# A change to a kernel

A Trainium2 kernel in raw Bass. Each change is traced through the code before it is run; then its result is given, and at the end why.

## The inputs

From the reference program:

~~~python
D_MODEL = 2048
BATCH = 1
SEQ = 256
DEPTH = 1
MIX_WIDTH = D_MODEL
GROUP_WIDTH = MIX_WIDTH // 4
HEAD_DIM = 128
N_HEADS_PER_MIXER = GROUP_WIDTH // HEAD_DIM
CHUNK = 128
SHORT_CONV = 3
CONFORMER_CONV = 31
POOL_WINDOWS = (2, 4, 8, 16)
POOL_GROUP = GROUP_WIDTH // len(POOL_WINDOWS)
D_FF = ((8 * D_MODEL // 3 + 255) // 256) * 256
PLE_DIM = 256
EPS = 1e-6
A_COLS = 2 * GROUP_WIDTH
B_COLS = 3 * GROUP_WIDTH
C_COLS = 2 * GROUP_WIDTH
D_COLS = GROUP_WIDTH
IN_COLS = A_COLS + B_COLS + C_COLS + D_COLS
N_MIXERS = 4
N_SWA = (DEPTH + 3) // N_MIXERS
N_RWKV = (DEPTH + 2) // N_MIXERS
N_MLSTM = (DEPTH + 1) // N_MIXERS
N_FOX = DEPTH // N_MIXERS
SWA_HEAD_DIM = 64
SWA_HEADS = D_MODEL // SWA_HEAD_DIM
SWA_KV_HEADS = SWA_HEADS // 8
SWA_GROUP = SWA_HEADS // SWA_KV_HEADS
SWA_WIDTH = SWA_HEADS * SWA_HEAD_DIM
SWA_KV_WIDTH = SWA_KV_HEADS * SWA_HEAD_DIM
SWA_IN = 2 * SWA_WIDTH + 2 * SWA_KV_WIDTH
SWA_WINDOW = 128
SWA_BLOCK = 128
REL_BUCKETS = 32
RWKV_N_MIX = 6
def setup_inputs(seed=0):
    out = dict(first_inputs(seed))
    for name, value in second_inputs(seed + 1).items():
        if name != "x":
            out[name + "_2"] = value
    return out
def setup_inputs(seed=0):
    import zlib
    import numpy as np
    out = dict(_drawn_inputs(seed))
    spreads = {}
    factors = {'sgu_ln_g': 5.931,
     'sgu_ln_b': 8.0,
     'sgu_b': 4.144,
     'cf_conv_b': 4.358,
     'cf_ln_g': 3.477,
     'cf_ln_b': 8.0,
     'norm_ple_g': 7.846,
     'rel_bias_2': 2.821,
     'swa_norm_2': 4.48,
     'swa_q_gain_2': 8.0,
     'swa_k_gain_2': 8.0,
     'swa_sinks_2': 32.509}
    for name, (base, spread) in spreads.items():
        noise = np.random.default_rng([zlib.crc32(name.encode()), seed]).standard_normal(out[name].shape)
        drawn = base * np.exp(spread * noise) if base else spread * noise
        out[name] = __import__('jax').numpy.asarray(drawn.astype(out[name].dtype))
    for name, factor in factors.items():
        out[name] = (out[name] * factor).astype(out[name].dtype)
    return out
~~~

## The kernel

This version passes the check below. Parts that the changes do not touch are left out, as marked.

~~~python
import numpy as np
from contextlib import ExitStack
import concourse.bass as bass
import concourse.mybir as mybir
F32 = mybir.dt.float32
F32R = mybir.dt.float32r
ALU = mybir.AluOpType
ACT = mybir.ActivationFunctionType
AX = mybir.AxisListType.X
P = 128
D = 2048
S = 256
T = S // P
CW = 512
NG = D // CW
KT = D // P
CK = 2
EPS = 1e-6
RAW = 8
SPL = 4
TAPS = 31
WINDOWS = (2, 4, 8, 16)
HD = 64
HG = 8
MASKED = -1e30
IN_ORDER = (6, 5, 2, 4, 3, 7, 1, 0)
U_G, U_A, U_H, U_CG, U_BG, U_D, U_V, U_U = range(8)
OUT_ROWS = (4, 6, 12, 14, 0, 2, 8, 10)
SWA_ORDER = (4, 0, 1, 2, 3, 5, 6, 7, 8)
UNITS = [(8, e) for e in "adadaaaa"]
UNITS += [(1, "a")] * 4
UNITS += [(8, "d")] * 4
FFN_UNIT = len(UNITS)
# ... lines 34 to 37 left out
PLE_UNIT = len(UNITS)
UNITS += [(8, "a")] * 4
SWA_UNIT = len(UNITS)
UNITS += [(8, "a")] * 9
SO_UNIT = len(UNITS)
UNITS += [(8, "d")] * 4
START = [sum(n for n, _ in UNITS[:u]) for u in range(len(UNITS) + 1)]
PROJ_UNIT, OUT_UNIT = 8, 12
HALVES = "d" + "xx" * 4 + "d" + "dx" + "aa" + "aa" + "dd" + "aa" + "xx" + "dd" + "aa" + "xx"
H_MIX, H_X, H_VEC, H_INIT, H_HC, H_SC, H_BG, H_PZ, H_PO, H_CB, H_CN, H_OA = 0, 1, 9, 10, 12, 14, 16, 18, 20, 22, 24, 26
H_FFN = len(HALVES)
HALVES += "xx" * 4
H_HID = len(HALVES)
HALVES += "xx" * 11
H_PLE = len(HALVES)
HALVES += "xx" * 4
H_SWA = len(HALVES)
HALVES += "xx" * 4
H_K = len(HALVES)
HALVES += "aa"
H_Q, H_PT, H_PV, H_OG = {}, {}, {}, {}
# ... lines 59 to 64 left out
    H_PT[q, 0] = len(HALVES); HALVES += "aa"
    H_PV[q, 0] = len(HALVES); HALVES += "d"
    H_PT[q, 1] = len(HALVES); HALVES += "aa"
# ... lines 68 to 72 left out
    H_PT[q, 2] = len(HALVES); HALVES += "aa"
# ... lines 74 to 76 left out
ROUNDS = ((0, 0, 8, 1), (1, 0, 4, 2), (1, 4, 4, 2))
BUSY = (35, 40, 47, 56, 57, 60, 61, 62, 63)
class Lap:
    def __init__(self, oct=0, a=0, d=0, h=0):
        self.oct, self.a, self.d, self.h = oct, a, d, h
    @classmethod
    def at(cls, r, j=0):
        return cls(12 * r + 2 * j, 4 * r + j, 8 * r + j, 8 * r + 2 * j)
ONCE = Lap()
# ... lines 86 to 98 left out
def pool_counts():
    return np.array([[min(t + 1, w) for w in WINDOWS for t in range(16)]], np.float32)
def build(nc, x, p, norm_mix_g, w_in, sgu_ln_g, sgu_ln_b, sgu_w, sgu_b, sc_conv_w, cf_conv_w,
# ... lines 102 to 104 left out
    def rows(w):
        return w.rearrange("l (k p) n -> p (l k) n", p=P)
    win_v, wout_v, wg_v, wu_v, wd_v = map(rows, (w_in, w_out, w_gate, w_up, w_down))
    wpg_v, wpp_v, swi_v, swo_v = map(rows, (w_ple_gate, w_ple_proj, swa_w_in, swa_w_out))
    x_v = x.rearrange("b (t p) n -> p (b t) n", p=P)
    out_v = out.rearrange("b (t p) n -> p (b t) n", p=P)
    with ExitStack() as ctx:
        def sb(name, shape, dt=F32):
            return ctx.enter_context(nc.sbuf_tensor(name, shape, dt))
        def bank(name):
            return ctx.enter_context(nc.psum_tensor(name, [P, 512], F32))
        def sem(name):
            return ctx.enter_context(nc.semaphore(name))
# ... lines 118 to 120 left out
        yh, yl = sb("yh", [P, KT, S], F32R), sb("yl", [P, KT, S], F32R)
        hh, hl = sb("hh", [P, KT, S], F32R), sb("hl", [P, KT, S], F32R)
        resid = sb("resid", [P, T, D])
        wide = sb("wide", [P, T, D])
        big = sb("big", [P, D])
        tile = [sb(f"tile{i}", [P, 1024]) for i in range(8)]
        def tok(i):
            return tile[i][:].rearrange("p (t n) -> p t n", t=T)
        def feat(i):
            return tile[i][:].rearrange("p (k n) -> p k n", k=4)
        conv_term = wide[:, 0, 3 * CW:4 * CW].rearrange("p (i n) -> p i n", i=2)
        ident = sb("ident", [P, P])
        flip = sb("flip", [P, P])
        vec = sb("vec", [P, 114])
        cw = sb("cw", [P, TAPS * 4])
        gfs = sb("gfs", [P, KT])
        gqk = sb("gqk", [P, 1])
        sinks = sb("sinks", [P, 32])
        rcount = sb("rcount", [P, 4, 16])
        first16 = sb("first16", [P, 4, 16])
        minus_half = sb("minus_half", [P, 16])
        ssq = sb("ssq", [P, 4, T, NG])
        ssq_x1 = sb("ssq_x1", [P, T])
        ms = sb("ms", [P, 12, 16])
        eps_ms = sb("eps_ms", [P, 12, 16])
# ... lines 146 to 156 left out
        V_MIX, V_FFN, V_PLE, V_FIN, V_SWA = 0, 16, 32, 48, 64
        V_CB, V_LG, V_LB, V_SC, V_PS, V_SB, V_Q, V_K = 80, 84, 88, 92, 104, 108, 112, 113
        R_X, R_SGU, R_CONF, R_FFN, R_PLE, R_FIN, R_SWA, R_K, R_Q = range(9)
        acc = [[bank(f"acc{i}{t}") for t in range(T)] for i in range(2)]
        tp = [bank(f"tp{i}") for i in range(2)]
        sp = [bank(f"sp{i}") for i in range(2)]
        x_in = [sem(f"x_in{c}") for c in range(8)]
        mix_in = sem("mix_in")
# ... lines 165 to 175 left out
        feat_hi = sem("feat_hi")
        consts = sem("consts")
        masked = sem("masked")
        prod = sem("prod")
# ... lines 180 to 184 left out
        conv = sem("conv")
        conv_terms = sem("conv_terms")
        conv_pool = sem("conv_pool")
        mix_hi = sem("mix_hi")
        mix_ready = sem("mix_ready")
        bias_psum = sem("bias_psum")
        bias_sb = sem("bias_sb")
        sgu_ready = sem("sgu_ready")
        sgu_sum = sem("sgu_sum")
        oa_ready = sem("oa_ready")
        pooled = sem("pooled")
        x1_ready = sem("x1_ready")
        kv_flipped = sem("kv_flipped")
        kv_ready = sem("kv_ready")
        kd_ready = sem("kd_ready")
        q_squares = sem("q_squares")
        scores = sem("scores")
        scored = sem("scored")
        smax = sem("smax")
        expd = sem("expd")
        og_ready = sem("og_ready")
        last_bank = sem("last_bank")
        last_sums = sem("last_sums")
        stored = sem("stored")
        def wait_left(eng, u, lap=ONCE):
            e = UNITS[u][1]
            n = sum(1 for _, o in UNITS[:u + 1] if o == e)
            eng.wait_ge(left[e], n + (lap.a if e == "a" else lap.d))
        def wait_unit(eng, u, lap=ONCE):
            eng.wait_ge(used, START[u + 1] + 8 * lap.oct)
        def taker(h):
            return "a" if HALVES[h] == "a" else "d"
        def wait_half_left(eng, h, lap=ONCE):
            n = sum(1 for i in range(h + 1) if taker(i) == taker(h))
            eng.wait_ge(tp_left[taker(h)], n + (lap.h if taker(h) == "d" else 0))
        def wait_half(eng, h, lap=ONCE):
            eng.wait_ge(tp_ready, h + 1 + lap.h)
        def hi_count(h):
            return sum(1 for i in range(h + 1) if HALVES[i] == "x")
        def bank_of(h):
            return (sp if h in (H_X + 2, H_X + 3, H_X + 6, H_X + 7) else tp)[h % 2]
        def before(h):
            if h in (H_MIX, H_X, H_X + 2, H_X + 3):
                return None
            return h - 4 if H_X + 4 <= h <= H_X + 9 else h - 2
        def half_tile(h):
            return bank_of(h)[:].rearrange("p (k n) -> p k n", k=2)
# ... lines 232 to 252 left out
        def conv_operands(lag, f):
            col = 4 * (TAPS - 1 - lag) + f
            return feat(0)[:, f, 0:S - lag], cw[:, col:col + 1], vec[:, V_CB + f:V_CB + f + 1]
        block = ctx.enter_context(nc.Block())
        @block.sync
        def _(sp_):
            def load(s, view, k, col, lap=ONCE):
                if s >= RAW:
                    sp_.wait_ge(lo_ready, s - RAW + 1 + 8 * lap.oct)
                sp_.dma_start(w_raw[:, s % RAW], view[:, bass.ds(k, CK), bass.ds(col, CW)]).then_inc(
                    raw_in[s % RAW], 16)
            for c in range(8):
                cols = slice(S * c, S * (c + 1))
                sp_.dma_start(resid[:, :, cols], x_v[:, :, cols]).then_inc(x_in[c], 16)
                load(c, win_v, CK * c, CW * IN_ORDER[0])
            for dst, src in small_loads:
                sp_.dma_start(dst, src).then_inc(params_in, 16)
            for u in range(1, 8):
                for c in range(8):
                    load(START[u] + c, win_v, CK * c, CW * IN_ORDER[u])
            for j in range(NG):
                load(START[PROJ_UNIT + j], wpp_v, 0, CW * j)
            for j in range(NG):
                for c in range(8):
                    load(START[OUT_UNIT + j] + c, wout_v, OUT_ROWS[c], CW * j)
            def load_pair(s, col, lap=ONCE):
                for c in range(8):
                    load(s + c, wg_v, CK * c, col, lap)
                for c in range(8):
                    load(s + 8 + c, wu_v, CK * c, col, lap)
            load_pair(START[FFN_UNIT], 0)
            with sp_.Fori(0, 2) as r:
                with sp_.Fori(0, 3) as j:
                    load_pair(START[FFN_UNIT + 2], (r * 4 + j) * CW + CW, Lap.at(r, j))
                for d in range(4):
                    for c in range(8):
                        load(START[FFN_UNIT + 8 + d] + c, wd_v, r * KT + CK * c, CW * d, Lap.at(r))
                load_pair(START[FFN_UNIT + 12], r * (4 * CW) + 4 * CW, Lap.at(r))
            base = FFN_UNIT + 26
            with sp_.Fori(0, 2) as j:
                load_pair(START[base], j * CW + 9 * CW, Lap(oct=2 * j))
            for d in range(4):
                for c in range(6):
                    load(START[base + 4 + d] + c, wd_v, 2 * KT + CK * c, CW * d)
            for j in range(NG):
                for c in range(8):
                    load(START[PLE_UNIT + j] + c, wpg_v, CK * c, CW * j)
            for j, col in enumerate(SWA_ORDER):
                for c in range(8):
                    load(START[SWA_UNIT + j] + c, swi_v, CK * c, CW * col)
            for j in range(NG):
                for c in range(8):
                    load(START[SO_UNIT + j] + c, swo_v, CK * c, CW * j)
            for j in range(NG - 1):
                wait_left(sp_, SO_UNIT + j)
                sp_.dma_start(out_v[:, :, CW * j:CW * (j + 1)], resid[:, :, CW * j:CW * (j + 1)]).then_inc(stored, 16)
            for t in range(T):
                sp_.wait_ge(last_sums, t + 1)
                sp_.dma_start(out_v[:, t, 3 * CW:], resid[:, t, 3 * CW:]).then_inc(stored, 16)
            sp_.wait_ge(stored, 16 * (NG - 1 + T))
        @block.gpsimd
        def _(pool):
            pool.memset(ident[:], 0.0).then_inc(consts, 1)
            pool.memset(flip[:], 0.0).then_inc(consts, 1)
            pool.memset(minus_half[:], -0.5).then_inc(consts, 1)
            pool.wait_ge(consts, 3)
            pool.memset(tile[4][32:33, 896:928], 1.0).then_inc(consts, 1)
            pool.wait_ge(consts, 4)
            pool.affine_select(out=ident[:], in_=ident[:], compare_op=ALU.not_equal, fill=1.0, base=0,
                               pattern=[[-1, P]], channel_multiplier=1).then_inc(consts, 1)
            pool.affine_select(out=flip[:], in_=flip[:], compare_op=ALU.not_equal, fill=1.0, base=1 - P,
                               pattern=[[1, P]], channel_multiplier=1).then_inc(consts, 1)
            pool.wait_ge(x_in[3], 16)
            for dst, src in other_loads:
                pool.dma_start(dst, src).then_inc(late_in, 16)
            pool.wait_ge(late_in, 16 * len(other_loads))
            causal = tile[6][:, 0:512].rearrange("p (h n) -> p h n", h=4)
            pool.affine_select(out=causal, in_=causal, compare_op=ALU.is_ge, fill=0.0, base=0,
                               pattern=[[0, 4], [-1, P]], channel_multiplier=1).then_inc(masked, 1)
            def rsqrt(k, src, n, scale):
                pool.wait_ge(want, k + 1)
                pool.tensor_scalar(eps_ms[:, k, 0:n], src, scale, EPS, ALU.mult, ALU.add).then_inc(eps_done, 1)
                pool.wait_ge(eps_done, k + 1)
                pool.tensor_tensor(rs[:, k, 0:n], eps_ms[:, k, 0:n], minus_half[:, 0:n], ALU.pow).then_inc(got, 1)
            rsqrt(R_X, ms[:, R_X, 0:T], T, 1.0 / D)
            pool.wait_ge(bias_sb, 1)
            pool.dma_start(bias_rows, tile[4][0:32, 512:896]).then_inc(bias_out, 16)
            wait_half_left(pool, H_HC + 1)
            for lag in range(TAPS):
                dst, (src, w_, bias) = feat(1)[:, 3, lag:S], conv_operands(lag, 3)
                if lag == 0:
                    pool.tensor_scalar(dst, src, w_, bias, ALU.mult, ALU.add).then_inc(conv_pool, 1)
                    continue
                term = conv_term[:, lag % 2, 0:S - lag]
                pool.tensor_scalar(term, src, w_, None, ALU.mult).then_inc(conv_terms, 1)
                pool.wait_ge(conv_terms, lag)
                pool.wait_ge(conv_pool, lag)
                pool.tensor_tensor(dst, dst, term, ALU.add).then_inc(conv_pool, 1)
            rsqrt(R_SGU, mv[:, :, 1], 8, 1.0)
            rsqrt(R_CONF, cmv[:, :, 1], T, 1.0)
            pool.wait_ge(sgu_ready, 1)
            pool.dma_start(big[:, :], final_norm_g.rearrange("(l n) -> l n", l=1).partition_broadcast(P)).then_inc(bias_in, 16)
            for k in (R_FFN, R_PLE, R_FIN):
                rsqrt(k, ms[:, k, 0:T], T, 1.0 / D)
            rsqrt(R_SWA, ssq_x1[:], T, 1.0 / D)
            def load_bias(g):
                src = bass.AP(bias_rows.tensor, g * HG * 3 * P, [[1, P], [3 * P, HG], [1, 2 * P]])
                pool.dma_start(big[:].rearrange("p (h n) -> p h n", h=HG), src).then_inc(bias_in, 16)
            pool.wait_ge(x1_ready, 1)
            pool.wait_ge(bias_out, 16)
            load_bias(0)
            rsqrt(R_K, ms[:, R_K, 0:8], 8, 1.0 / HD)
            for g in range(4):
                wait_left(pool, SWA_UNIT + 1 + g)
                pool.tensor_tensor(tile[5][:], tile[1][:], tile[1][:], ALU.mult).then_inc(q_squares, 1)
                if g:
                    pool.wait_ge(scored, 3 * g)
                    load_bias(g)
                rsqrt(R_Q + g, ms[:, R_Q + g, :], 16, 1.0 / HD)
        @block.scalar
        def _(act):
            def split(s, lap=ONCE):
                act.wait_ge(raw_in[s % RAW], 16 * (s // RAW + 1) + 16 * lap.oct)
                if s >= SPL:
                    act.wait_ge(used, s - SPL + 1 + 8 * lap.oct)
                act.activation(w_hi[:, s % SPL], w_raw[:, s % RAW], ACT.Copy).then_inc(hi_ready, 1)
            def take(u, dst, func, scale, lap=ONCE):
                wait_unit(act, u, lap)
                for t in range(T):
                    s_ = scale if isinstance(scale, float) else scale[:, t:t + 1]
                    last = act.activation(dst[:, t], acc[u % 2][t][:], func, scale=s_)
                last.then_inc(left["a"], 1)
            def high(h, dst, gains=None, lap=ONCE, halves=2):
                for i in range(halves):
                    wait_half(act, h + i, lap)
                    if gains is None:
                        last = act.activation(dst[:, 2 * i:2 * i + 2], half_tile(h + i), ACT.Copy)
                    else:
                        for k in range(2):
                            last = act.activation(dst[:, 2 * i + k], half_tile(h + i)[:, k], ACT.Copy,
                                                  scale=gains[:, 2 * i + k:2 * i + k + 1])
                    last.then_inc(feat_hi, 1)
            def copy(h, dst, scale=1.0):
                for i in range(2):
                    wait_half(act, h + i)
                    act.activation(dst[:, 512 * i:512 * (i + 1)], tp[(h + i) % 2][:], ACT.Copy,
                                   scale=scale).then_inc(tp_left["a"], 1)
            def square(row, j, junk=6):
                if row or j:
                    act.wait_ge(squares, 8 * row + 2 * j)
                for t in range(T):
                    act.activation(tok(junk)[:, t], resid[:, t, CW * j:CW * (j + 1)], ACT.Square,
                                   accum_out=ssq[:, row, t, j:j + 1]).then_inc(squares, 1)
            rx = rs[:, R_X]
            act.dma_start(tile[0][V_MIX:V_MIX + KT, 0:P], norm_mix_g.rearrange("l (k p) -> (l k) p", p=P)).then_inc(mix_in, 16)
            act.wait_ge(consts, 3)
            act.activation(rden[:, 11, :], minus_half[:, 0:8], ACT.Copy)
            for u in range(8):
                for c in range(8):
                    s = START[u] + c
                    if s == 0:
                        wait_half_left(act, H_MIX)
                        high(H_X, yh[:, 0:2], vec[:, V_MIX:V_MIX + 2], halves=1)
                    split(s)
                    if u == 0 and c:
                        high(H_X + c, yh[:, 2 * c:2 * c + 2], vec[:, V_MIX + 2 * c:V_MIX + 2 * c + 2], halves=1)
                    if u == 0 and c >= 4:
                        square(0, c - 4, junk=2)
# ... lines 421 to 423 left out
                    if (u, c) == (1, 5):
                        wait_half(act, H_INIT + 1)
                        act.activation(hh[:, 12:14], half_tile(H_INIT + 1), ACT.Copy).then_inc(feat_hi, 1)
                        act.wait_ge(bias_psum, 1)
                        act.activation(tile[4][0:32, 512:896], sp[0][0:32, 0:384], ACT.Copy).then_inc(bias_sb, 1)
                    if (u, c) == (2, 7):
                        copy(H_HC, tile[0])
                    if (u, c) == (3, 3):
                        wait_left(act, U_A)
                        take(U_H, tok(2), ACT.Copy, rx)
                    if (u, c) == (4, 7):
                        act.wait_ge(bias_out, 16)
# ... lines 436 to 438 left out
                    if (u, c) == (6, 1):
                        wait_half_left(act, H_BG + 1)
                        act.activation(hh[:, 0:4], feat(5), ACT.Copy).then_inc(mix_hi, 1)
                    if (u, c) == (6, 3):
                        take(U_D, tok(3), ACT.Copy, rx)
# ... lines 444 to 454 left out
            for j in range(NG):
                for c in range(8):
# ... lines 457 to 459 left out
                    if (j, c) == (0, 1):
# ... lines 461 to 469 left out
                        wait_half_left(act, H_CN + 1)
                        act.activation(hh[:, 12:16], feat(6), ACT.Copy).then_inc(mix_hi, 1)
                    if (j, c) == (0, 3):
                        high(H_OA, hh[:, 8:12])
# ... lines 474 to 508 left out
            with act.Fori(0, 2) as j:
                lap = Lap(2 * j, j, j, 2 * j)
                for c in range(16):
# ... lines 512 to 514 left out
                    if c == 11:
                        wait_left(act, base - 1, lap)
                        take(base, tok(0), ACT.Silu, rf, lap)
            for d in range(4):
                for c in range(6):
# ... lines 520 to 522 left out
                    if d and c == 4:
                        wait_left(act, base + 4 + d - 1)
                        square(2, d - 1)
                    if d and c == 5:
# ... lines 527 to 547 left out
            def exp(g, r):
                n = 3 * g + r
                _, h0, nh, nk = ROUNDS[r]
                act.wait_ge(smax, n + 1)
                sv = tile[(2, 6)[n % 2]][:].rearrange("p (h n) -> p h n", h=nh)
                for i in range(nh):
                    act.activation(sv[:, i], sv[:, i], ACT.Exp, bias=negm[:, n, i:i + 1],
                                   accum_out=ssum[:, n, i:i + 1])
                act.activation(ssink[:, n, 0:nh], ssink[:, n, 0:nh], ACT.Exp).then_inc(expd, 1)
            for v in range(9):
                for c in range(8):
                    split(START[SWA_UNIT + v] + c)
                    if (v, c) == (0, 3):
                        act.wait_ge(x1_ready, 3)
                        take(PLE_UNIT + 3, tok(0), ACT.Sigmoid, rp)
                    if (v, c) == (0, 4):
                        act.wait_ge(x1_ready, 4)
                        square(3, 3)
                    if (v, c) == (0, 5):
                        high(H_SWA + 6, hh[:, 12:16], gfs[:, 12:16])
                    if (v, c) in ((0, 7), (1, 0)):
                        t = v
                        act.wait_ge(x1_ready, 5)
                        act.activation(wide[:, t], resid[:, t], ACT.Square,
                                       accum_out=ssq_x1[:, t:t + 1]).then_inc(squares, 1)
                    if (v, c) == (1, 3):
                        act.wait_ge(prod, 2)
                        take(SWA_UNIT, tok(0), ACT.Copy, rr)
                    if (v, c) == (1, 7):
                        act.wait_ge(kv_flipped, 1)
                        for t in range(T):
                            last = act.activation(tok(0)[:, t], sp[t][:], ACT.Copy)
                        last.then_inc(kv_ready, 1)
                    if (v, c) == (2, 6):
                        copy(H_K, tile[3])
                    if c == 0 and 3 <= v <= 6:
                        copy(H_Q[v - 3], tile[4], gqk[:, 0:1])
                    if c == 0 and v >= 7:
                        high(H_OG[v - 7], yh[:, 4 * (v - 7):4 * (v - 7) + 4])
                    if c == 2 and 4 <= v <= 7:
                        copy(H_PT[v - 4, 2], tile[7])
                    if c == 2 and 3 <= v <= 6:
                        exp(v - 3, 0)
                    if c == 3 and 2 <= v <= 5:
                        take(SWA_UNIT + v - 1, tok(1), ACT.Copy, rr)
                    if c == 3 and v >= 6:
                        if v > 6:
                            act.wait_ge(og_ready, v - 6)
                        take(SWA_UNIT + v - 1, tok(1), ACT.Silu, rr)
                    if c == 4 and 3 <= v <= 6:
                        exp(v - 3, 1)
                    if c == 5 and 3 <= v <= 6:
                        copy(H_PT[v - 3, 0], tile[7])
                    if c == 6 and 3 <= v <= 6:
                        exp(v - 3, 2)
                    if c == 7 and 3 <= v <= 6:
                        copy(H_PT[v - 3, 1], tile[7])
            for j in range(NG):
                for c in range(8):
# ... lines 607 to 615 left out
        def _(dve):
            steps = [0]
            def step(ins):
                steps[0] += 1
                ins.then_inc(vstep, 1)
                dve.wait_ge(vstep, steps[0])
            def split(s, lap=ONCE):
                dve.wait_ge(hi_ready, s + 1 + 8 * lap.oct)
                dve.tensor_tensor(w_lo[:, s % SPL], w_raw[:, s % RAW], w_hi[:, s % SPL].bitcast(F32),
                                  ALU.subtract).then_inc(lo_ready, 1)
            def low(h, dst, hi, gains=None, lap=ONCE, halves=2):
                for i in range(halves):
                    dve.wait_ge(feat_hi, hi_count(h + i) + lap.h)
                    if gains is None:
                        last = dve.tensor_tensor(dst[:, 2 * i:2 * i + 2], half_tile(h + i),
                                                 hi[:, 2 * i:2 * i + 2].bitcast(F32), ALU.subtract)
                    else:
                        for k in range(2):
                            f = 2 * i + k
                            last = dve.scalar_tensor_tensor(dst[:, f], half_tile(h + i)[:, k], gains[:, f:f + 1],
                                                            hi[:, f].bitcast(F32), ALU.mult, ALU.subtract)
                    last.then_inc(tp_left["d"], 1)
            def add_resid(u, j, lap=ONCE):
                wait_unit(dve, u, lap)
                for t in range(T):
                    cols = resid[:, t, CW * j:CW * (j + 1)]
                    last = dve.tensor_tensor(cols, acc[u % 2][t][:], cols, ALU.add)
                last.then_inc(left["d"], 1)
            def request(k, count):
                dve.wait_ge(squares, count)
                dve.tensor_reduce(ms[:, k, 0:T], ssq[:, {R_X: 0, R_FFN: 1, R_PLE: 2, R_FIN: 3}[k]], AX,
                                  ALU.add).then_inc(want, 1)
            rx = rs[:, R_X]
            wait_half(dve, H_MIX)
            dve.tensor_copy(vec[:, V_MIX:V_MIX + KT], tp[H_MIX % 2][:, 0:KT]).then_inc(tp_left["d"], 1)
            def conv_steps(lag):
                for f in range(3):
                    dst, (src, w_, bias) = feat(1)[:, f, lag:S], conv_operands(lag, f)
                    if lag == 0:
                        dve.tensor_scalar(dst, src, w_, bias, ALU.mult, ALU.add).then_inc(conv, 1)
                    else:
                        dve.wait_ge(conv, 3 * (lag - 1) + f + 1)
                        dve.scalar_tensor_tensor(dst, src, w_, dst, ALU.mult, ALU.add).then_inc(conv, 1)
            for u in range(8):
                for c in range(8):
# ... lines 661 to 671 left out
                    if (u, c) == (1, 3):
# ... lines 673 to 676 left out
                        dve.tensor_tensor(gfs[:], vec[:, V_FIN:V_FIN + KT], vec[:, V_SWA:V_SWA + KT],
                                          ALU.mult).then_inc(prod, 1)
                        dve.scalar_tensor_tensor(gqk[:], vec[:, V_Q:V_Q + 1], HD ** -0.5, vec[:, V_K:V_K + 1],
                                                 ALU.mult, ALU.mult)
# ... lines 681 to 716 left out
                    if (u, c) == (5, 7):
                        for i in range(2):
                            wait_half(dve, H_BG + i)
                            part = tile[5][:, 512 * i:512 * (i + 1)]
                            dve.tensor_tensor(part, part, tp[(H_BG + i) % 2][:], ALU.mult).then_inc(tp_left["d"], 1)
                    if (u, c) == (6, 1):
                        dve.wait_ge(mix_hi, 1)
                        dve.tensor_tensor(hl[:, 0:4], feat(5), hh[:, 0:4].bitcast(F32), ALU.subtract).then_inc(mix_ready, 1)
                    if (u, c) == (7, 0):
                        wait_half_left(dve, H_PZ + 1)
# ... lines 727 to 777 left out
            for t in range(T):
                dve.tensor_scalar(tok(4)[:, t], tp[(H_CB + t) % 2][:], cmv[:, t, 0:1], rs[:, R_CONF, t:t + 1],
                                  ALU.subtract, ALU.mult).then_inc(tp_left["d"], 1)
            for j in range(NG):
                for c in range(8):
# ... lines 783 to 793 left out
                    if (j, c) == (0, 2):
                        dve.wait_ge(mix_hi, 2)
                        dve.tensor_tensor(hl[:, 12:16], feat(6), hh[:, 12:16].bitcast(F32), ALU.subtract).then_inc(mix_ready, 1)
                    if (j, c) == (0, 3):
                        low(H_OA, hl[:, 8:12], hh[:, 8:12])
# ... lines 799 to 804 left out
            def hidden(u, lap=ONCE):
                wait_left(dve, u, lap)
                wait_unit(dve, u + 1, lap)
                for t in range(T):
                    last = dve.scalar_tensor_tensor(tok(1)[:, t], acc[(u + 1) % 2][t][:], rf[:, t:t + 1],
                                                    tok(0)[:, t], ALU.mult, ALU.mult)
                last.then_inc(left["d"], 1)
            def pair(s, lap, before, half=None, kt=None, first=False):
                for c in range(16):
                    split(s + c, lap)
                    if c == 3:
                        before()
                    if first and c == 5:
                        low(H_FFN + 6, yl[:, 12:16], yh[:, 12:16], vec[:, V_FFN + 12:V_FFN + 16])
                        request(R_FFN, 16)
                    if kt is not None and c == 5:
                        low(half, hl[:, bass.ds(kt, 4)], hh[:, bass.ds(kt, 4)], None, lap)
# ... lines 822 to 853 left out
            def add_gated(j):
                wait_left(dve, PLE_UNIT + j)
                step(dve.tensor_tensor(tok(0), tok(0), wide[:, :, CW * j:CW * (j + 1)], ALU.mult))
                cols = resid[:, :, CW * j:CW * (j + 1)]
                dve.tensor_tensor(cols, cols, tok(0), ALU.add).then_inc(x1_ready, 1)
            for j in range(NG):
                for c in range(8):
# ... lines 861 to 871 left out
            def query_stats(g):
                dve.wait_ge(q_squares, g + 1)
                dve.tensor_reduce(ms[:, R_Q + g, :], tile[5][:].rearrange("p (h n) -> p h n", n=HD), AX,
                                  ALU.add).then_inc(want, 1)
            def softmax_max(g, r):
                n = 3 * g + r
                t, h0, nh, nk = ROUNDS[r]
                dve.wait_ge(scores, n + 1)
                if r == 0:
                    dve.wait_ge(got, R_Q + g + 1)
                    dve.wait_ge(bias_in, 16 * (g + 2))
                w = P * nk
                sv = tile[(2, 6)[n % 2]][:].rearrange("p (h n) -> p h n", h=nh)
                bias = big[:].rearrange("p (h n) -> p h n", h=HG)
                for i in range(nh):
                    src = sp[i % 2][:, w * (i // 2):w * (i // 2) + w]
                    h = h0 + i
                    last = dve.scalar_tensor_tensor(sv[:, i], src, rs[:, R_Q + g, 8 * t + h:8 * t + h + 1],
                                                    bias[:, h, 0:w], ALU.mult, ALU.add)
                last.then_inc(scored, 1)
                dve.wait_ge(scored, n + 1)
                step(dve.tensor_reduce(smx[:, n, 0:nh], sv, AX, ALU.max))
                snk = sinks[:, HG * g + h0:HG * g + h0 + nh]
                step(dve.tensor_tensor(smx[:, n, 0:nh], smx[:, n, 0:nh], snk, ALU.max))
                dve.tensor_scalar(negm[:, n, 0:nh], smx[:, n, 0:nh], -1.0, None, ALU.mult)
                dve.tensor_tensor(ssink[:, n, 0:nh], snk, smx[:, n, 0:nh], ALU.subtract).then_inc(smax, 1)
            def weighted(g, r):
                n = 3 * g + r
                t, h0, nh, nk = ROUNDS[r]
                dve.wait_ge(expd, n + 1)
                step(dve.tensor_tensor(rden[:, n, 0:nh], ssum[:, n, 0:nh], ssink[:, n, 0:nh], ALU.add))
                step(dve.reciprocal(rden[:, n, 0:nh], rden[:, n, 0:nh]))
                h = H_PV[g, r]
                wait_half(dve, h)
                dst = wide[:, t, CW * g + HD * h0:CW * g + HD * (h0 + nh)].rearrange("p (h n) -> p h n", n=HD)
                src = tp[h % 2][:, 0:HD * nh].rearrange("p (h n) -> p h n", n=HD)
                by = rden[:, n, 0:nh].unsqueeze(2).to_broadcast([P, nh, HD])
                dve.tensor_tensor(dst, src, by, ALU.mult).then_inc(tp_left["d"], 1)
            def gated(g):
                wait_left(dve, SWA_UNIT + 5 + g)
                cols = wide[:, :, CW * g:CW * (g + 1)]
                if g == 3:
                    wait_half_left(dve, H_PV[3, 2])
                dve.tensor_tensor(cols, cols, tok(1), ALU.mult).then_inc(og_ready, 1)
            for v in range(9):
                for c in range(8):
                    split(START[SWA_UNIT + v] + c)
                    if (v, c) == (0, 3):
                        add_gated(3)
# ... lines 921 to 923 left out
                    if (v, c) == (0, 6):
                        dve.wait_ge(got, R_FIN + 1)
                        dve.wait_ge(bias_in, 16)
                        for t in range(T):
                            last = dve.scalar_tensor_tensor(resid[:, t], resid[:, t], rs[:, R_FIN, t:t + 1], big[:],
                                                            ALU.mult, ALU.mult)
                        last.then_inc(x1_ready, 1)
                    if (v, c) == (1, 1):
                        dve.wait_ge(squares, 34)
                        dve.engine_nop().then_inc(want, 1)
                    if (v, c) == (1, 2):
                        dve.wait_ge(got, R_SWA + 1)
                        dve.tensor_tensor(rr[:], rs[:, R_FIN, 0:T], rs[:, R_SWA, 0:T], ALU.mult).then_inc(prod, 1)
                    if (v, c) == (2, 0):
                        dve.wait_ge(kv_ready, 1)
                        kv = tok(0)[:, :, 0:256]
                        step(dve.tensor_tensor(tok(5)[:, :, 0:256], kv, kv, ALU.mult))
                        for t in range(T):
                            last = dve.tensor_reduce(ms[:, R_K, 4 * t:4 * t + 4],
                                                     tok(5)[:, t, 0:256].rearrange("p (h n) -> p h n", n=HD), AX, ALU.add)
                        last.then_inc(want, 1)
                    if (v, c) == (2, 1):
                        dve.wait_ge(got, R_K + 1)
                        for t in range(T):
                            k_ = tok(0)[:, t, 0:256].rearrange("p (h n) -> p h n", n=HD)
                            by = rs[:, R_K, 4 * t:4 * t + 4].unsqueeze(2).to_broadcast([P, 4, HD])
                            kd = tok(2)[:, t].rearrange("p (h d n) -> p h d n", h=4, d=2)
                            for d in range(2):
                                last = dve.tensor_tensor(kd[:, :, d], k_, by, ALU.mult)
                        last.then_inc(kd_ready, 1)
                    if c == 0 and v >= 7:
# ... lines 955 to 983 left out
            for t in range(T):
                dve.wait_ge(last_bank, t + 1)
                cols = resid[:, t, 3 * CW:]
                dve.tensor_tensor(cols, acc[(SO_UNIT + 3) % 2][t][:], cols, ALU.add).then_inc(last_sums, 1)
        @block.tensor
        def _(pe):
            def chunk(s, u, c, xh, xl, lap=ONCE, by_bank=None):
                if c == 0 and u >= 2:
                    wait_left(pe, u - 2, lap)
                pe.wait_ge(lo_ready, s + 1 + 8 * lap.oct)
                n = UNITS[u][0]
                for t in range(T):
                    for k in range(CK):
                        f = CK * c + k
                        dst, tk = acc[u % 2][t][:], slice(P * t, P * (t + 1))
                        pe.matmul(dst, xh[:, f, tk], w_lo[:, s % SPL, k], start=(f == 0), stop=False)
                        pe.matmul(dst, xh[:, f, tk], w_hi[:, s % SPL, k], start=False, stop=False)
                        last = pe.matmul(dst, xl[:, f, tk], w_hi[:, s % SPL, k], start=False,
                                         stop=(f == CK * n - 1))
                    if by_bank is not None:
                        last.then_inc(by_bank, 1)
                if by_bank is None:
                    last.then_inc(used, 1)
            def free(h, lap=ONCE):
                if before(h) is not None:
                    wait_half_left(pe, before(h), lap)
            def to_features(h, src, lap=ONCE):
                for i in range(2):
                    free(h + i, lap)
                    for k in range(2):
                        for t in range(T):
                            f = 2 * i + k
                            last = pe.transpose(half_tile(h + i)[:, k, P * t:P * (t + 1)],
                                                src[:, t, P * f:P * (f + 1)], ident[:])
                    last.then_inc(tp_ready, 1)
            def blocks(h, src, n=8):
                for b in range(n):
                    i = b // 4
                    if b % 4 == 0:
                        free(h + i)
                    last = pe.transpose(tp[(h + i) % 2][:, P * (b % 4):P * (b % 4 + 1)], src(b), ident[:])
                    if b % 4 == 3:
                        last.then_inc(tp_ready, 1)
            def keep_busy(n):
                for _ in range(n):
                    pe.matmul(acc[1][0][:, 0:P], ident[:], ident[:], start=True, stop=True)
            pe.wait_ge(consts, 5)
            keep_busy(5)
            pe.wait_ge(mix_in, 16)
            pe.transpose(tp[H_MIX % 2][:, 0:KT], tile[0][0:KT, 0:P], ident[0:KT, 0:KT]).then_inc(tp_ready, 1)
            def turn_x(c):
                pe.wait_ge(x_in[c], 16)
                free(H_X + c)
                for k in range(2):
                    for t in range(T):
                        f = CK * c + k
                        last = pe.transpose(half_tile(H_X + c)[:, k, P * t:P * (t + 1)],
                                            resid[:, t, P * f:P * (f + 1)], ident[:])
                last.then_inc(tp_ready, 1)
            def first_chunk(c):
                def products(xs, ws, start, stop):
                    for t in range(T):
                        for k in range(CK):
                            f = CK * c + k
                            last = pe.matmul(acc[0][t][:], xs[:, f, P * t:P * (t + 1)], ws[:, c % SPL, k],
                                             start=start and f == 0, stop=stop and f == KT - 1)
                    return last
                pe.wait_ge(feat_hi, hi_count(H_X + c))
                pe.wait_ge(hi_ready, c + 1)
                products(yh, w_hi, True, False)
                if c < 7:
                    turn_x(c + 1)
                pe.wait_ge(lo_ready, c + 1)
                products(yh, w_lo, False, False)
                wait_half_left(pe, H_X + c)
                products(yl, w_hi, False, True).then_inc(used, 1)
            turn_x(0)
            keep_busy(4)
            for u in range(8):
                for c in range(8):
                    if u == 0:
                        first_chunk(c)
                    else:
                        chunk(START[u] + c, u, c, yh, yl)
                    if (u, c) == (1, 0):
                        pe.wait_ge(consts, 6)
                        pe.wait_ge(params_in, 16 * len(small_loads))
                        free(H_VEC)
                        pe.transpose(tp[H_VEC % 2][:, 0:114], tile[0][0:114, 0:P], ident[0:114, 0:114])
                        pe.transpose(tp[H_VEC % 2][:, P:P + 124], tile[1][0:124, 0:P],
                                     ident[0:124, 0:124]).then_inc(tp_ready, 1)
                        pe.wait_ge(masked, 1)
                        blocks(H_INIT, lambda b: tile[6][:, P * b:P * (b + 1)], 4)
                        free(H_INIT + 1)
                        for k in range(2):
                            for t in range(T):
                                last = pe.transpose(half_tile(H_INIT + 1)[:, k, P * t:P * (t + 1)],
                                                    tok(5)[:, 0, 256 * t + P * k:256 * t + P * (k + 1)], ident[:])
                        last.then_inc(tp_ready, 1)
                        pe.matmul(sp[0][0:32, 0:384], tile[4][0:33, 896:928], tile[4][0:33, 0:384],
                                  start=True, stop=True).then_inc(bias_psum, 1)
                    if (u, c) == (2, 4):
                        wait_left(pe, U_A)
# ... lines 1087 to 1140 left out
            def pair(s, u, lap, half=None, first=False):
                for c in range(16):
                    if first and c == 6:
                        wait_half_left(pe, H_FFN + 7)
                    chunk(s + c, u + c // 8, c % 8, yh, yl, lap)
                    if first and c == 2:
                        wait_left(pe, OUT_UNIT + 3)
                        to_features(H_FFN + 6, resid[:, :, 3 * CW:])
                    if half is not None and c == 2:
                        wait_left(pe, u - 1, lap)
                        to_features(half, tok(1), lap)
# ... lines 1152 to 1171 left out
            for d in range(4):
                for c in range(6):
# ... lines 1174 to 1179 left out
                    if (d, c) == (0, 2):
                        wait_left(pe, base + 3)
                        to_features(H_HID + 20, tok(1))
                    if d and c == 2:
# ... lines 1184 to 1199 left out
            def score(g, r):
                n = 3 * g + r
                t, h0, nh, nk = ROUNDS[r]
                if n:
                    pe.wait_ge(scored, n)
                if r == 0:
                    wait_half_left(pe, H_Q[g] + 1)
                w = P * nk
                for i in range(nh):
                    h = h0 + i
                    rows_ = slice(HD * (h % 2), HD * (h % 2) + HD)
                    last = pe.matmul(sp[i % 2][:, w * (i // 2):w * (i // 2) + w],
                                     feat(4)[rows_, h // 2, P * t:P * (t + 1)], feat(3)[rows_, g, 2 * P - w:2 * P],
                                     start=True, stop=True)
                last.then_inc(scores, 1)
            def turn(g, r):
                n = 3 * g + r
                pe.wait_ge(expd, n + 1)
                blocks(H_PT[g, r], lambda b: tile[(2, 6)[n % 2]][:, P * b:P * (b + 1)])
            def weigh(g, r):
                t, h0, nh, nk = ROUNDS[r]
                wait_half_left(pe, H_PT[g, r] + 1)
                h = H_PV[g, r]
                free(h)
                for i in range(nh):
                    for k in range(nk):
                        last = pe.matmul(tp[h % 2][:, HD * i:HD * (i + 1)], tile[7][:, P * (nk * i + k):P * (nk * i + k + 1)],
                                         tok(0)[:, T - nk + k, 256 + HD * g:256 + HD * (g + 1)], start=(k == 0), stop=(k == nk - 1))
                last.then_inc(tp_ready, 1)
            for v in range(9):
                for c in range(8):
                    u = SWA_UNIT + v
                    if (v, c) == (0, 0):
                        wait_half_left(pe, H_SWA + 5)
                    if (v, c) == (0, 6):
                        wait_half_left(pe, H_SWA + 7)
                    chunk(START[u] + c, u, c, hh, hl)
                    if (v, c) == (0, 2):
                        pe.wait_ge(x1_ready, 4)
                        to_features(H_SWA + 6, resid[:, :, 3 * CW:])
                    if (v, c) == (1, 4):
                        wait_left(pe, SWA_UNIT)
                        for t in range(T):
                            last = pe.matmul(sp[t][:], flip[:], tok(0)[:, T - 1 - t], start=True, stop=True)
                        last.then_inc(kv_flipped, 1)
                    if (v, c) == (2, 3):
                        pe.wait_ge(kd_ready, 1)
                        to_features(H_K, tok(2))
                    if c == 0 and 3 <= v <= 6:
                        score(v - 3, 1)
                    if c == 1 and 4 <= v <= 7:
                        weigh(v - 4, 2)
                    if c == 2 and 3 <= v <= 6:
                        turn(v - 3, 0)
                        score(v - 3, 2)
                    if c == 3 and 3 <= v <= 6:
                        weigh(v - 3, 0)
# ... lines 1257 to 1284 left out
_INS = ["x", "p", "norm_mix_g", "w_in", "sgu_ln_g", "sgu_ln_b", "sgu_w", "sgu_b", "sc_conv_w", "cf_conv_w",
# ... lines 1286 to 1288 left out
def kernel(**inputs):
# ... lines 1290 to 1295 left out
    for name in _INS:
        a = _np.ascontiguousarray(inputs[name])
        arrays[f"in_{name}"] = a
        args.append(nc.dram_tensor(f"in_{name}", a.shape, _mybir.dt.from_np(a.dtype), kind="ExternalInput").ap())
    for name, a in (("buckets", bucket_rows()), ("counts", pool_counts())):
        arrays[f"const_{name}"] = a
        args.append(nc.dram_tensor(f"const_{name}", a.shape, _mybir.dt.float32, kind="ExternalInput").ap())
    out = nc.dram_tensor("out", (1, S, D), _mybir.dt.float32, kind="ExternalOutput").ap()
    bias_rows = nc.dram_tensor("bias_rows", (32, 3 * P), _mybir.dt.float32, kind="Internal").ap()
# ... lines 1305 to 1308 left out
~~~

## The check

Each version is built for the chip and then run in the instruction-level simulator with its race detector on. The run must end, and the outputs must be finite and agree with the reference within bounds. A version can fail by a data race, a semaphore race, a deadlock, NaN or inf, wrong values, a read of memory that it has not written, or a refusal by the build. The simulator fills memory that was never written with NaN and refuses most reads of bytes that still belong to an earlier tile.

## Change 1, to the kernel above

~~~diff
--- before.py
+++ after.py
@@ -130,7 +130,6 @@
             return tile[i][:].rearrange("p (k n) -> p k n", k=4)
         conv_term = wide[:, 0, 3 * CW:4 * CW].rearrange("p (i n) -> p i n", i=2)
         ident = sb("ident", [P, P])
-        flip = sb("flip", [P, P])
         vec = sb("vec", [P, 114])
         cw = sb("cw", [P, TAPS * 4])
         gfs = sb("gfs", [P, KT])
@@ -194,8 +193,6 @@
         oa_ready = sem("oa_ready")
         pooled = sem("pooled")
         x1_ready = sem("x1_ready")
-        kv_flipped = sem("kv_flipped")
-        kv_ready = sem("kv_ready")
         kd_ready = sem("kd_ready")
         q_squares = sem("q_squares")
         scores = sem("scores")
@@ -313,15 +310,11 @@
         @block.gpsimd
         def _(pool):
             pool.memset(ident[:], 0.0).then_inc(consts, 1)
-            pool.memset(flip[:], 0.0).then_inc(consts, 1)
             pool.memset(minus_half[:], -0.5).then_inc(consts, 1)
-            pool.wait_ge(consts, 3)
-            pool.memset(tile[4][32:33, 896:928], 1.0).then_inc(consts, 1)
-            pool.wait_ge(consts, 4)
+            pool.wait_ge(consts, 2)
             pool.affine_select(out=ident[:], in_=ident[:], compare_op=ALU.not_equal, fill=1.0, base=0,
                                pattern=[[-1, P]], channel_multiplier=1).then_inc(consts, 1)
-            pool.affine_select(out=flip[:], in_=flip[:], compare_op=ALU.not_equal, fill=1.0, base=1 - P,
-                               pattern=[[1, P]], channel_multiplier=1).then_inc(consts, 1)
+            pool.memset(tile[4][32:33, 896:928], 1.0).then_inc(consts, 1)
             pool.wait_ge(x_in[3], 16)
             for dst, src in other_loads:
                 pool.dma_start(dst, src).then_inc(late_in, 16)
@@ -405,7 +398,7 @@
                                    accum_out=ssq[:, row, t, j:j + 1]).then_inc(squares, 1)
             rx = rs[:, R_X]
             act.dma_start(tile[0][V_MIX:V_MIX + KT, 0:P], norm_mix_g.rearrange("l (k p) -> (l k) p", p=P)).then_inc(mix_in, 16)
-            act.wait_ge(consts, 3)
+            act.wait_ge(consts, 2)
             act.activation(rden[:, 11, :], minus_half[:, 0:8], ACT.Copy)
             for u in range(8):
                 for c in range(8):
@@ -573,11 +566,6 @@
                     if (v, c) == (1, 3):
                         act.wait_ge(prod, 2)
                         take(SWA_UNIT, tok(0), ACT.Copy, rr)
-                    if (v, c) == (1, 7):
-                        act.wait_ge(kv_flipped, 1)
-                        for t in range(T):
-                            last = act.activation(tok(0)[:, t], sp[t][:], ACT.Copy)
-                        last.then_inc(kv_ready, 1)
                     if (v, c) == (2, 6):
                         copy(H_K, tile[3])
                     if c == 0 and 3 <= v <= 6:
@@ -935,7 +923,7 @@
                         dve.wait_ge(got, R_SWA + 1)
                         dve.tensor_tensor(rr[:], rs[:, R_FIN, 0:T], rs[:, R_SWA, 0:T], ALU.mult).then_inc(prod, 1)
                     if (v, c) == (2, 0):
-                        dve.wait_ge(kv_ready, 1)
+                        wait_left(dve, SWA_UNIT)
                         kv = tok(0)[:, :, 0:256]
                         step(dve.tensor_tensor(tok(5)[:, :, 0:256], kv, kv, ALU.mult))
                         for t in range(T):
@@ -1027,7 +1015,7 @@
             def keep_busy(n):
                 for _ in range(n):
                     pe.matmul(acc[1][0][:, 0:P], ident[:], ident[:], start=True, stop=True)
-            pe.wait_ge(consts, 5)
+            pe.wait_ge(consts, 3)
             keep_busy(5)
             pe.wait_ge(mix_in, 16)
             pe.transpose(tp[H_MIX % 2][:, 0:KT], tile[0][0:KT, 0:P], ident[0:KT, 0:KT]).then_inc(tp_ready, 1)
@@ -1066,7 +1054,7 @@
                     else:
                         chunk(START[u] + c, u, c, yh, yl)
                     if (u, c) == (1, 0):
-                        pe.wait_ge(consts, 6)
+                        pe.wait_ge(consts, 4)
                         pe.wait_ge(params_in, 16 * len(small_loads))
                         free(H_VEC)
                         pe.transpose(tp[H_VEC % 2][:, 0:114], tile[0][0:114, 0:P], ident[0:114, 0:114])
@@ -1209,13 +1197,17 @@
                     h = h0 + i
                     rows_ = slice(HD * (h % 2), HD * (h % 2) + HD)
                     last = pe.matmul(sp[i % 2][:, w * (i // 2):w * (i // 2) + w],
-                                     feat(4)[rows_, h // 2, P * t:P * (t + 1)], feat(3)[rows_, g, 2 * P - w:2 * P],
+                                     feat(4)[rows_, h // 2, P * t:P * (t + 1)], feat(3)[rows_, g, 0:w][:, ::-1],
                                      start=True, stop=True)
                 last.then_inc(scores, 1)
             def turn(g, r):
                 n = 3 * g + r
                 pe.wait_ge(expd, n + 1)
-                blocks(H_PT[g, r], lambda b: tile[(2, 6)[n % 2]][:, P * b:P * (b + 1)])
+                nk = ROUNDS[r][3]
+                def keys(b):
+                    at = P * (b + nk - 1 - 2 * (b % nk))
+                    return tile[(2, 6)[n % 2]][:, at:at + P][:, ::-1]
+                blocks(H_PT[g, r], keys)
             def weigh(g, r):
                 t, h0, nh, nk = ROUNDS[r]
                 wait_half_left(pe, H_PT[g, r] + 1)
@@ -1224,7 +1216,7 @@
                 for i in range(nh):
                     for k in range(nk):
                         last = pe.matmul(tp[h % 2][:, HD * i:HD * (i + 1)], tile[7][:, P * (nk * i + k):P * (nk * i + k + 1)],
-                                         tok(0)[:, T - nk + k, 256 + HD * g:256 + HD * (g + 1)], start=(k == 0), stop=(k == nk - 1))
+                                         tok(0)[:, k, 256 + HD * g:256 + HD * (g + 1)], start=(k == 0), stop=(k == nk - 1))
                 last.then_inc(tp_ready, 1)
             for v in range(9):
                 for c in range(8):
@@ -1237,11 +1229,6 @@
                     if (v, c) == (0, 2):
                         pe.wait_ge(x1_ready, 4)
                         to_features(H_SWA + 6, resid[:, :, 3 * CW:])
-                    if (v, c) == (1, 4):
-                        wait_left(pe, SWA_UNIT)
-                        for t in range(T):
-                            last = pe.matmul(sp[t][:], flip[:], tok(0)[:, T - 1 - t], start=True, stop=True)
-                        last.then_inc(kv_flipped, 1)
                     if (v, c) == (2, 3):
                         pe.wait_ge(kd_ready, 1)
                         to_features(H_K, tok(2))
~~~

### Trace

1. The hunks, in order:
- The SBUF tensor `flip` [P, P] goes, and so do the semaphores `kv_flipped` and `kv_ready`.
- Pool start: the memset and select of `flip` go. The ones-memset of `tile[4][32:33, 896:928]` moves after the ident select. The `consts` total falls from 6 to 4.
- ScalarE: the wait on `consts` goes from 3 to 2. The copy of `sp[t]` over `tok(0)` at (1,7) is removed.
- VectorE (2,0): the wait on `kv_ready` becomes `wait_left(dve, SWA_UNIT)`.
- TensorE: the `consts` waits go from 5 to 3 and from 6 to 4.
- `score`: the moving operand becomes `feat(3)[rows_, g, 0:w][:, ::-1]`.
- `turn`: 128-column blocks are read backwards at a new offset.
- `weigh`: the V block index goes from `T - nk + k` to `k`.
- TensorE (1,4): the flip matmuls into `sp[0]`, `sp[1]` and their wait are removed.

2. The `consts` counts. Pool now issues the ident memset (1), the minus_half memset (2), `pool.wait_ge(consts, 2)`, the ident affine_select (3) and the tile[4] memset (4). ScalarE waits for 2 and reads `minus_half[:, 0:8]`. Nothing can raise the count past 2 without Pool's own wait at 2, so both memsets are complete.

3. Can TensorE's wait for 3 be met by the tile[4] memset rather than the select? Both are Pool instructions with no wait between them. The select covers 128 partitions and the memset covers one, so the short one might seem able to overtake. The Trainium skill's PSUM page states that the GpSimdE queue is strict FIFO. Its GPSIMD page adds that cores may run ahead, but an instruction completes only when all eight cores are done. Each core takes the select before the memset, so the memset cannot complete while a core is still in the select. The third increment is therefore the select's, and `keep_busy(5)` reads a finished ident.

4. The wait for 4 at (1,0) precedes the bias matmul on `tile[4][0:33, 896:928]`, whose row 32 is that memset. The printed increments total four, so 4 is reachable. The memset writes a location independent of ident, so it needs no wait for the select. The `small_loads` destinations are in left-out lines. The memset had no order against those loads before either; its bytes are unchanged and it depends on no newly removed load wait. A use of `consts` above 4 in left-out lines cannot be ruled out by the printed text, but none is printed.

5. What order did the flip produce? `flip` is the antidiagonal, and the old matmul put old block `T-1-t` with reversed partitions into block t. Position i of the 256 held token 255-i. Now `tok(0)` stays natural, with block t, partition p as token 128t+p. K goes through `kd` in `tok(2)`, `to_features(H_K, tok(2))` and `copy(H_K, tile[3])`, so `feat(3)` column s is token s.

6. Scores, round 0: t=0, nk=1, w=128. The old slice 128:256 held tokens 127..0. The new slice 0:128 reversed is also tokens 127..0. Rounds 1 and 2: w=256. Old columns 0:256 held tokens 255..0, and the new 0:256 reversed gives the same. The bias AP in `big` is unchanged and still fits. Head, row and output columns are unchanged: for i=3, w=256, `sp[1][:, 256:512]` lies within one bank.

7. Turn, nk=1: `at = P*(b + 0 - 0)` = P·b. For b=0, columns 0..127 are tokens 127..0, and reversing makes partition p token p. b=7 gives at=896, ending at 1024, in bounds. `weigh` uses `tok(0)[:, 0]`, tokens 0..127. This matches.

8. Turn, nk=2: b=0 gives at=128, whose columns hold tokens 127..0, reversed to 0..127. b=1 gives at=128·(1+1-2)=0, whose tokens 255..128 reverse to 128..255. b=4 gives 640 and b=5 gives 512. b=6 gives 896 and b=7 gives 768, so the last pair stays inside 1024. `weigh` pairs transposed block 2i with `tok(0)[:, 0]` and 2i+1 with `tok(0)[:, 1]`. Each key meets its own value. `blocks` calls `src(b)` immediately, so the closure over nk holds the current round.

9. Are the backward operands legal? They are fp32 in SBUF with one partition dimension and a free step of -1 element. The partition step is untouched and the start is the last element, 4-byte aligned. The TensorE page lists negative weight column steps for FWL, so signed steps exist in the encoding; FWL itself is not for fp32. The moving width is at most 256. The Trainium skill does not say how the builder slices with `::-1`. Both uses apply it to a 2-D view ([64, w] and [128, 128]), so the expected meaning is plain.

10. VectorE (2,0) now reads `tok(0)[:, :, 0:256]`. The writer is ScalarE's `take(SWA_UNIT, tok(0), ACT.Copy, rr)`, with `last.then_inc(left["a"], 1)` after both t writes. `wait_left` computes the count including SWA_UNIT, an "a" unit. That closes the RAW. Nothing printed writes `tok(0)` later in the SWA loop; later takes go to `tok(1)`.

11. Does TensorE's V read still follow that write? `weigh` starts with `wait_half_left(pe, H_PT[g, r] + 1)`, an increment by ScalarE's `copy(H_PT...)`, issued after (1,3). `chunk` at unit SWA_UNIT+2 also waits for SWA_UNIT to be left. The RAW has two closing waits.

12. Could VectorE, now released earlier, overwrite `tok(5)` or `tok(2)` under a reader? The take at (1,3) waits for `used` through all of unit SWA_UNIT, so all TensorE work before that increment is complete. The TensorE SWA lines between (1,0) and (1,4) touch neither buffer. ScalarE between (1,3) and (1,7) has only `split`. Pool's first write of `tile[5]` comes after `rsqrt(R_K, ...)`, which needs the `want` raised after VectorE's reduces of `tok(5)`.

13. The sp banks: removing the flip matmuls and the ScalarE reads also removes their ordering. The first score waits for `H_Q[0] + 1` left by ScalarE, whose bias read of `sp[0]` was long before. VectorE's reads of sp during H_X are covered by `wait_half_left(pe, H_X + c)` in `first_chunk`. No unordered user of sp remains in the printed lines.

14. Can it stall? The take at (1,3) needs prod 2 from VectorE (1,2) and unit SWA_UNIT from TensorE; both precede VectorE (2,0). `kd_ready` comes at VectorE (2,1), before it supplies the `lo_ready` for (2,3), and TensorE asks for it only after chunk (2,3). Pool's R_K stage is unchanged. No cycle appears.

15. Weighing: the riskiest new access is the reversed fp32 operand in `turn` and `score`, whose index arithmetic closes through `at = P * (b + nk - 1 - 2 * (b % nk))` together with `tok(0)[:, k, ...]`. The riskiest ordering closes through `wait_left(dve, SWA_UNIT)`. What remains is how the builder treats a negative step, and the left-out lines. The forecast is a pass.

Verdict before the run: it passes the check (chance of passing: 85 in 100).

### Result

The version was refused by the build.

~~~text
AssertionError: matmul: the stationary operand (lhsT) lowers to [[1024, 128], [-1, 128]], whose free dimension has a negative step; the compiler back end reads the stationary operand back to front, so lhsT cannot be reversed (the compiler back end: "RHS AP cannot have negative stride")
  line 976, in build: @block.tensor
  line 1240, in _: turn(v - 3, 0)
  line 1210, in turn: blocks(H_PT[g, r], keys)
  line 1012, in blocks: last = pe.transpose(tp[(h + i) % 2][:, P * (b % 4):P * (b % 4 + 1)], src(b), ident[:])
~~~

## Trying a fix

The message refuses a reversed stationary operand. `turn(v - 3, 0)` passes `keys` to `blocks`, whose `pe.transpose` takes `src(b)` as lhsT. The change's `[:, ::-1]` turns that 128-column block of a 1024-column tile into [[1024, 128], [-1, 128]]. The moving operand reversed in `score(v - 3, 1)` was traced earlier at c == 0 and was not refused. A repair must put ascending key tokens on the transposed partitions to match the natural V blocks without reversing lhsT. Scores can stay ascending from the start: K is read forwards, `turn` takes block b at P * b, and only the bias runs backwards. The old column c held token w-1-c, so token s needs `bias[:, h, 0:w]` at w-1-s. Mending only `turn` would pair reversed probabilities with natural V. No other printed stationary operand is reversed.

~~~diff
--- before.py
+++ after.py
@@ -876,5 +876,5 @@
                     h = h0 + i
                     last = dve.scalar_tensor_tensor(sv[:, i], src, rs[:, R_Q + g, 8 * t + h:8 * t + h + 1],
-                                                    bias[:, h, 0:w], ALU.mult, ALU.add)
+                                                    bias[:, h, 0:w][:, ::-1], ALU.mult, ALU.add)
                 last.then_inc(scored, 1)
                 dve.wait_ge(scored, n + 1)
@@ -1198,5 +1198,5 @@
                     rows_ = slice(HD * (h % 2), HD * (h % 2) + HD)
                     last = pe.matmul(sp[i % 2][:, w * (i // 2):w * (i // 2) + w],
-                                     feat(4)[rows_, h // 2, P * t:P * (t + 1)], feat(3)[rows_, g, 0:w][:, ::-1],
+                                     feat(4)[rows_, h // 2, P * t:P * (t + 1)], feat(3)[rows_, g, 0:w],
                                      start=True, stop=True)
                 last.then_inc(scores, 1)
@@ -1204,9 +1204,5 @@
                 n = 3 * g + r
                 pe.wait_ge(expd, n + 1)
-                nk = ROUNDS[r][3]
-                def keys(b):
-                    at = P * (b + nk - 1 - 2 * (b % nk))
-                    return tile[(2, 6)[n % 2]][:, at:at + P][:, ::-1]
-                blocks(H_PT[g, r], keys)
+                blocks(H_PT[g, r], lambda b: tile[(2, 6)[n % 2]][:, P * b:P * (b + 1)])
             def weigh(g, r):
                 t, h0, nh, nk = ROUNDS[r]
~~~

Both TensorE operands now step forwards. Columns, transposed blocks and `tok(0)[:, k]` all carry ascending tokens for nk 1 and 2, while the reversed bias keeps each distance p+s'-127 with s' = w-1-s. Maximum and sum ignore key order apart from rounding. No count, buffer or wait changes. The new risk is VectorE's negative-step second input, beside the change's own `consts` total of 4, which left-out lines could contradict. A pass is likely. Chance of passing: 85 in 100.

The patched version failed with a data race.

~~~text
RaceCondition: Serialization hazard (Pool instruction with Q7 core 2 writing SBUF partitions 32-47 then Pool instruction with Q7 core 0 writing SBUF partitions 32-47): the earlier instruction is Pool instruction #8 and engine Pool is only synchronized with Pool instructions through #6 when the current instruction issues; two Q7 cores both reading, or both writing, the same 16 SBUF partitions at the same time can corrupt data and hang the Pool engine (seen on trn2 hardware). Make the Pool engine wait for the earlier instruction's completion before it issues the current one.
Earlier instruction:
I-1242 :  PL TensorScalarAffineSelect out=[dt.float32@ident_set:[[128, 128], [1, 128]]] in=[R[Pool_val_1065353216_1243], dt.float32@ident_set:[[128, 128], [1, 128]]] base=0 pattern=[[-1, 128]] channel_multiplier=1 compare_op=AluOpType.not_equal fill_value=nan  update:S[consts]++1
Current instruction:
[cut]
~~~

### A second try, on top of the first

The build no longer refuses an operand, so the first fault is gone and a fault that it hid now shows. The message names Pool's ident select as earlier instruction #8, with core 2 on partitions 32-47, while Pool is synchronised only through #6. Its current instruction is cut, but core 0 on 32-47 fits the next printed one, `pool.memset(tile[4][32:33, 896:928], 1.0)`: cores count from the operand's start partition, here 32. The change moved that memset behind the select and left only `pool.wait_ge(consts, 2)` ahead of both. Completion order does not keep the two cores apart. The move also dropped the wait after the memset, leaving the same clash with the later `causal` select, which starts at partition 0. Waits for 3 before and 4 after keep the moved order and TensorE's count of 3.

~~~diff
--- before.py
+++ after.py
@@ -315,5 +315,7 @@
             pool.affine_select(out=ident[:], in_=ident[:], compare_op=ALU.not_equal, fill=1.0, base=0,
                                pattern=[[-1, P]], channel_multiplier=1).then_inc(consts, 1)
+            pool.wait_ge(consts, 3)
             pool.memset(tile[4][32:33, 896:928], 1.0).then_inc(consts, 1)
+            pool.wait_ge(consts, 4)
             pool.wait_ge(x_in[3], 16)
             for dst, src in other_loads:
~~~

The wait for 3 completes the ident select before core 0 writes row 32, and the wait for 4 completes that write before any later Pool instruction. Four printed increments make both counts reachable from Pool's own earlier work, so no stall arises. TensorE's waits for 3 and 4 now name the select and the memset exactly. The remaining risk is a later fault, such as the reversed bias or an ordering in left-out lines, that this early race hid. Chance of passing: 87 in 100.

The patched version passed the check.

The run confirms that a forward lhsT with a reversed bias input builds and gives values within bounds, and that the race is gone; the patched version was not run on a chip. It cures both faults. No run tested the waits for 3 and 4 separately. The message reports only the clash in front of the memset; the one with the `causal` select is read from the code, and the DMAs and the wait on `late_in` that stand between may already keep that pair apart. Pool gives up any overlap of the memset with the select, and K's reversed read gives way to the bias's. Moving the memset back before the select, with a wait for 3 between, would also do if TensorE's first wait on `consts` became 4.

## Why change 1 failed

The deciding rule, that lhsT may have no negative free step, comes from the message. A transpose counts its data as stationary: it computes `in.T @ identity`, where a matmul computes `lhsT.T @ rhs` (the Trainium skill, TensorE page). Before the change `flip` did the reversal as a matrix, so every operand ran forwards.

The refusal hid a second fault. Two Q7 cores may not both write the same 16 partitions at once, and an instruction's cores are counted from its own start partition. Before the change `pool.wait_ge(consts, 3)` and `pool.wait_ge(consts, 4)` stood on either side of the memset and kept it apart from its neighbours.

On a chip. The build refuses this version, so no program exists and nothing reaches a chip.

The trace in hindsight. Step 9 went wrong. It rested on "signed steps exist in the encoding" and "the expected meaning is plain", treating both reversed operands alike. It never asked whether the one in `turn` is the stationary operand.

Step 9 also borrowed the column-step range that the TensorE page gives as a condition for FWL, while noting that FWL is not for fp32. That range does not say what the builder accepts for lhsT. The printed call to `pe.transpose` showed the role.

Steps 3 and 4 missed the second fault. Step 3 asked only which increment comes first, although it noted that cores may run ahead. Step 4 concluded that the memset "needs no wait for the select" because it writes a location independent of `ident`. Different bytes do not settle it: the memset starts at partition 32 and the select at partition 0, so different cores serve partitions 32-47. The waits that the diff removed or moved were the printed clue.

The arithmetic of steps 6 to 8 recounts correctly, so the reversal was refused for its operand, not its indices.

To carry over. When a change reverses an operand on TensorE with `::-1`, settle first whether it is the stationary or the moving one, counting a transpose's data as stationary: this build refuses a negative free step on lhsT, even where every index is right. When it moves a Pool instruction or drops a wait beside it, compare the start partitions of the neighbours, since separate bytes do not keep two Q7 cores off the same 16 partitions.
